# A change to a kernel

A Trainium2 kernel in raw Bass. Each change is traced through the code before it is run; then its result is given, and at the end why.

## The inputs

From the reference program:

~~~python
D_MODEL = 1024
BATCH = 1
SEQ = 256
DEPTH = 2
D_MIX = D_MODEL
D_ATTN = D_MIX // 2
D_CONV = D_MIX - D_ATTN
N_HEADS = 4
QK_NOPE = 128
QK_ROPE = 64
V_HEAD = D_ATTN // N_HEADS
Q_LORA = 256
KV_LORA = 128
CONV_WIDTH = 3
D_IN = Q_LORA + KV_LORA + QK_ROPE + 3 * D_CONV
ROPE_BASE = 10000.0
Q_BLOCK = 128
D_FF = 2816
N_EXPERTS = 8
TOP_K = 2
D_FF_EXPERT = 3584
N_DENSE = (DEPTH + 1) // 2
N_MOE = DEPTH // 2
RMS_EPS = 1e-6
LN_EPS = 1e-5
DEEPNORM_ALPHA = (2 * DEPTH) ** 0.25
DEEPNORM_BETA = (8 * DEPTH) ** -0.25
ADA_INIT_SCALE = 0.1
kernel_name = "hybrid_mla_shortconv_moe_deepnorm_adaln"
_drawn_inputs = setup_inputs
def setup_inputs(seed: int = 0) -> dict:
    key = jax.random.key(seed)
    ks = iter(jax.random.split(key, 32))
    nrm = lambda shape, std: jax.random.normal(next(ks), shape, jnp.float32) * std
    gain = lambda shape: 1.0 + nrm(shape, 0.01)
    L = DEPTH
    x = nrm((BATCH, SEQ, D_MODEL), 1.0)
    c = nrm((BATCH, D_MODEL), 1.0)
    positions = (jnp.arange(SEQ, dtype=jnp.int32)[None, :]
                 + jax.random.randint(next(ks), (BATCH, 1), 0, 1024, dtype=jnp.int32))
    b_ada = nrm((L, 6, D_MODEL), 0.01)
    b_ada = b_ada.at[:, 2].add(1.0).at[:, 5].add(1.0).reshape(L, 6 * D_MODEL)
    return {
        "x": x,
        "c": c,
        "positions": positions,
        "w_in": nrm((L, D_MODEL, D_IN), D_MODEL ** -0.5),
        "q_norm_g": gain((L, Q_LORA)),
        "kv_norm_g": gain((L, KV_LORA)),
        "w_uq": nrm((L, Q_LORA, N_HEADS * (QK_NOPE + QK_ROPE)), Q_LORA ** -0.5),
        "w_ukv": nrm((L, KV_LORA, N_HEADS * (QK_NOPE + V_HEAD)), KV_LORA ** -0.5),
        "conv_w": nrm((L, CONV_WIDTH, D_CONV), CONV_WIDTH ** -0.5),
        "mix_norm_g": gain((L, D_MIX)),
        "w_o": nrm((L, D_MIX, D_MODEL), D_MIX ** -0.5 * DEEPNORM_BETA),
        "w_ada": nrm((L, D_MODEL, 6 * D_MODEL), D_MODEL ** -0.5 * ADA_INIT_SCALE),
        "b_ada": b_ada,
        "ln1_g": gain((L, D_MODEL)),
        "ln1_b": nrm((L, D_MODEL), 0.01),
        "ln2_g": gain((L, D_MODEL)),
        "ln2_b": nrm((L, D_MODEL), 0.01),
        "ffn_w_gate": nrm((N_DENSE, D_MODEL, D_FF), D_MODEL ** -0.5),
        "ffn_w_up": nrm((N_DENSE, D_MODEL, D_FF), D_MODEL ** -0.5),
        "ffn_w_down": nrm((N_DENSE, D_FF, D_MODEL), D_FF ** -0.5 * DEEPNORM_BETA),
        "moe_router_w": nrm((N_MOE, D_MODEL, N_EXPERTS), D_MODEL ** -0.5),
        "moe_router_b": nrm((N_MOE, N_EXPERTS), 0.01),
        "moe_w_gate": nrm((N_MOE, N_EXPERTS, D_MODEL, D_FF_EXPERT), D_MODEL ** -0.5),
        "moe_w_up": nrm((N_MOE, N_EXPERTS, D_MODEL, D_FF_EXPERT), D_MODEL ** -0.5),
        "moe_w_down": nrm((N_MOE, N_EXPERTS, D_FF_EXPERT, D_MODEL), D_FF_EXPERT ** -0.5 * DEEPNORM_BETA),
    }
def setup_inputs(seed=0):
    import zlib
    import numpy as np
    out = dict(_drawn_inputs(seed))
    spreads = {}
    factors = {'q_norm_g': 6.894,
     'kv_norm_g': 8.0,
     'mix_norm_g': 8.0,
     'ln1_g': 2.713,
     'ln2_g': 3.415,
     'moe_router_b': 31.567,
     'ln2_b': 2.863}
    for name, (base, spread) in spreads.items():
        noise = np.random.default_rng([zlib.crc32(name.encode()), seed]).standard_normal(out[name].shape)
        drawn = base * np.exp(spread * noise) if base else spread * noise
        out[name] = __import__('jax').numpy.asarray(drawn.astype(out[name].dtype))
    for name, factor in factors.items():
        out[name] = (out[name] * factor).astype(out[name].dtype)
    return out
~~~

## The kernel

This version passes the check below. Parts that the changes do not touch are left out, as marked.

~~~python
from contextlib import ExitStack
import numpy as np
import concourse.bass as bass
from concourse import mybir
F32 = mybir.dt.float32
F32R = mybir.dt.float32r
I32 = mybir.dt.int32
ALU = mybir.AluOpType
ACT = mybir.ActivationFunctionType
AX_X = mybir.AxisListType.X
P = 128
D = 1024
KC = D // P
T = 256
TT = T // P
L = 2
HEADS, NOPE, ROPE, VH = 4, 128, 64, 128
# ... lines 18 to 20 left out
D_CONV = 512
CC = D_CONV // P
# ... lines 23 to 39 left out
UNIT = 1024
# ... lines 41 to 62 left out
BANK7 += [("ssq_conv", 1), ("ssq_attn", 1), ("ada", 1, 5, 0), ("ada", 1, 5, 1)]
ADA_ORDER = [("ada", l, n) for l in range(L) for n in range(2 * VECS)]
FF_ADA = [("ada", 0, 10), ("ada", 0, 11)] + [("ada", 1, n) for n in range(FF_STEPS - 2)]
# ... lines 66 to 70 left out
EARLY_AT = (0, 1, 5, 6)
HALVED = (2, 3, 4)
MIX_UNITS = 12
# ... lines 74 to 80 stand in the diff
        scale = 2.0 ** (bits - 1 - np.floor(np.log2(abs(rest))))
        part = float(np.floor(rest * scale) / scale)
        parts.append(part)
# ... lines 84 to 90 left out
def trunk(nc, a, out):
    with ExitStack() as ctx:
        def sb(name, shape, dt=F32, stack=ctx):
            return stack.enter_context(nc.sbuf_tensor(name, shape, dt))
        sems = {}
        def sem(name):
            sems[name] = ctx.enter_context(nc.semaphore(name))
            return sems[name]
        ps = ctx.enter_context(nc.psum_tensor("ps", [P, 8, 512], F32))
# ... lines 100 to 105 left out
        x_sb = sb("x_sb", [P, TT, D], stack=x_both)
        x_both.close()
        sb("x_first", [P, D])
        e_hi5 = sb("e_hi5", [P, D], F32R)
        yv = sb("yv", [P, TT, D])
        h_t = sb("h_t", [P, KC, T])
        ln_g = sb("ln_g", [P, D])
        ln_b = sb("ln_b", [P, D])
        gate1 = sb("gate1", [P, D])
        front = ExitStack()
        gate2 = sb("gate2", [P, D], stack=front)
        front.close()
        hx_hi0 = sb("hx_hi0", [P, KC // 2, T], F32R)
        ada_acc = sb("ada_acc", [P, 2, D])
        ada_bias = sb("ada_bias", [P, D])
        att_tmp = sb("att_tmp", [P, D], stack=front)
        front.close()
        hx_hi1 = sb("hx_hi1", [P, KC // 2, T], F32R)
        hx_lo0 = sb("hx_lo0", [P, KC // 2, T], F32R)
        ident = sb("ident", [P, P])
        sb("c_pad", [P, KC])
        ones = sb("ones", [P, P])
        causal = sb("causal", [P, P])
        before = sb("before", [P, P])
# ... lines 130 to 195 left out
        mix = ExitStack()
        zn = sb("zn", [P, TT, Q_LORA + KV_LORA], stack=mix)
        kr = sb("kr", [P, TT, 2, 2, ROPE], stack=mix)
        cq_t = sb("cq_t", [P, 2, T], stack=mix)
        ckv_t = sb("ckv_t", [P, T], stack=mix)
        kr_t = sb("kr_t", [P, 2, T], stack=mix)
        qr = sb("qr", [P, TT, HEADS, ROPE], stack=mix)
        qr_t = sb("qr_t", [P, 2, T], stack=mix)
        late = ExitStack()
        qn_t = sb("qn_t", [P, HEADS, T], stack=late)
        kn_t = sb("kn_t", [P, HEADS, T], stack=late)
        v_sb = sb("v_sb", [P, TT, HEADS * VH], stack=late)
# ... lines 208 to 220 stand in the diff
        bias_cols = cq_t[:, 1, 0:2 * KC].rearrange("p (v k) -> p v k", v=2)
        rp_k = cu[:, 0, 2:].rearrange("p (k t r) -> p k t r", k=4, t=TT)
        rp_q = h_t[:, 4:8, :].rearrange("p k (t h r) -> p k t h r", t=TT, h=HEADS)
        p0 = zn[:, :, :].rearrange("p t n -> p (t n)")[:, 0:HEADS * P].rearrange("p (h s) -> p h s", h=HEADS)
        p1, cv_t, a_t = gb_t, gc_t, cv
        p_t0, p_t1 = qn_t, kn_t[:, :, 0:P]
        sq = h_t[:, 0:CC, :]
        ff = ExitStack()
        sb("half_pad", [P, HALF_PAD], stack=ff)
        w_hi = sb("w_hi", [P, SRING, UNIT], F32R, ff)
# ... lines 231 to 260 left out
        unit_hi, unit_lo, unit_used = sem("unit_hi"), sem("unit_lo"), sem("unit_used")
        prm_loaded, x_loaded, ln_loaded, rt_loaded = (sem("prm_loaded"), [sem(f"x_loaded{h}") for h in range(2)],
# ... lines 263 to 268 stand in the diff
        c_ready, angles, trig_ready = sem("c_ready"), sem("angles"), sem("trig_ready")
        xn_ready, fold_ready = sem("xn_ready"), sem("fold_ready")
# ... lines 271 to 274 left out
        mix_hi, mix_lo, mix_used = sem("mix_hi"), sem("mix_lo"), sem("mix_used")
# ... lines 276 to 285 left out
        conv_folded, attn_folded = sem("conv_folded"), sem("attn_folded")
        conv_ready, conv_sq, conv_scaled = sem("conv_ready"), sem("conv_sq"), sem("conv_scaled")
        gstd_ready, grr_ready = sem("gstd_ready"), sem("grr_ready")
        yc_mm, yc_ready = sem("yc_mm"), sem("yc_ready")
        attn_mm, attn_sq, attn_scaled, ya_mm = sem("attn_mm"), sem("attn_sq"), sem("attn_scaled"), sem("ya_mm")
# ... lines 291 to 400 left out
        def slot_of(name):
            return raw[place_of[name]][:, :]
        def low_of(name):
            return low[place_of[name]][:, :]
        def wait_load(eng, name):
            eng.wait_ge(slot_full[place_of[name]], full_at[name])
# ... lines 407 to 436 left out
        def bank7(use):
            return BANK7.index(use)
        def prm_col(l, name, k=0, n=1):
            base = PRM_AT[name] + l * dict(SMALL)[name] + k
            return prm[:, base:base + n]
# ... lines 442 to 593 left out
        def _(act):
# ... lines 595 to 599 left out
            def ada_init(k):
                if k >= 2:
                    act.wait_ge(bank7_full, bank7(("ada", (k - 2) // VECS, (k - 2) % VECS,
                                                   ada_parts((k - 2) // VECS, (k - 2) % VECS) - 1)) + 1)
                if k in (3, 4):
                    wait_load(act, ("ada", 0, 2 * k))
                    act.activation(ada_acc[:, k % 2, :], slot_of(("ada", 0, 2 * k))[:, 0:D], ACT.Copy,
                                   scale=c_act[:, 0:1]).then_inc(ada_set, 1)
# ... lines 608 to 610 left out
                else:
                    act.activation(ada_acc[:, k % 2, :], ada_bias[:, :], ACT.Copy, scale=ident[:, k:k + 1]).then_inc(ada_set, 1)
            def drain_ada(l, vec, part=0, init=True):
                use = bank7(("ada", l, vec, part))
                act.wait_ge(bank7_full, use + 1)
                if vec in GATES:
                    act.activation((gate1 if vec == 2 else gate2)[:, part * 512:(part + 1) * 512], ps[:, 7, :],
                                   ACT.Copy).then_inc(bank7_free, 1)
                elif (l, vec) in TURNED:
                    row = {0: 0, 1: 1, 3: 2, 4: 3}[vec]
                    for c in range(4):
                        block = ps[:, 7, c * P:(c + 1) * P]
                        e = act.activation(block, block, ACT.Copy, accum_out=modc[:, l, row, 4 * part + c:4 * part + c + 1])
                    e.then_inc(bank7_free, 1)
                else:
                    row = {0: 0, 1: 1, 3: 2, 4: 3}[vec]
                    one = vec in (1, 4)
                    act.activation(modc[:, l, row, :], ps[:, 7, 0:KC], ACT.Identity,
                                   bias=ones[:, 0:1] if one else eps[:, 2:3]).then_inc(bank7_free, 1)
                k = l * VECS + vec
                if init and part == ada_parts(l, vec) - 1 and k + 2 < L * VECS and k + 2 not in (3, 4):
                    ada_init(k + 2)
            def modulate(v, l, row, last, t):
                act.wait_ge(fold_ready, v)
                shift, scale = modf[:, v, 0, :], modf[:, v, 1, :]
                tok = slice(t * P, (t + 1) * P)
                for c in range(KC) if t == 0 else ACT_C:
                    act.wait_ge(xt_mm, TT * KC * v + KC * t + (c | 3) + 1)
                    act.activation(h_t[:, c, tok], ps[:, XT_BANK[v][t] + c // 4, (c % 4) * P:(c % 4 + 1) * P], ACT.Identity,
                                   scale=scale[:, c:c + 1], bias=shift[:, c:c + 1]).then_inc(ht_ready, 1)
# ... lines 641 to 643 left out
            def ln_rows(k):
                if k >= 1:
                    act.wait_ge(x_ready, TT * k)
                for dst, src in ((ln_g, a[f"ln{k % 2 + 1}_g"]), (ln_b, a[f"ln{k % 2 + 1}_b"])):
                    act.dma_start(dst[:, :], src[k // 2:k // 2 + 1, :].to_broadcast([P, D])).then_inc(ln_loaded, 16)
            act.dma_start(c_rows, a["c"].rearrange("a (k p) -> (a k) p", p=P)).then_inc(c_loaded, 16)
            act.dma_start(bias_rows, a["b_ada"][0:1, 0:5 * D].rearrange("a (k p) -> (a k) p", p=P)).then_inc(rows_loaded, 16)
            act.dma_start(pos_rows, a["positions"].rearrange("a (t p) -> (a t) p", p=P)).then_inc(pos_loaded, 16)
            act.wait_ge(bias_zero, 1)
            act.dma_start(ada_bias[0:L * VECS, :], a["b_ada"].rearrange("l (v n) -> (l v) n", n=D)).then_inc(bias_loaded, 16)
# ... lines 654 to 665 left out
            def modulate_first(half):
                act.wait_ge(bank7_free, bank7(("ada", 0, half, 0)) + 1)
                for c in ((0, 1), (7,))[half]:
                    if half == 0:
                        act.wait_ge(xt_mm, TT * (c + 1))
                    act.activation(h_t[:, c, :], first_turned(c) if half == 0 else h_t[:, c, :], ACT.Identity,
                                   scale=modc[:, 0, 1, c:c + 1], bias=modc[:, 0, 0, c:c + 1]).then_inc(ht_ready, 1)
            def hold_second():
                act.wait_ge(xt_mm, TT * KC)
                act.activation(h_t[:, 4:8, :].rearrange("p c t -> p (c t)"), ps[:, 2:4, :].rearrange("p b n -> p (b n)"),
                               ACT.Copy).then_inc(xt_held, 1)
            def mixer(l):
# ... lines 678 to 684 left out
                def unit(n):
                    name, at, g = mix_weight(l, n)
                    if l == 0 and n in (0, 4):
                        act.wait_ge(half_full[(3, 4)[n // 4]], 16)
                    elif at == 0 or l == 0 and n in (2, 6):
                        wait_load(act, name)
# ... lines 691 to 696 stand in the diff
                        act.wait_ge(ht2_ready, (2, 5)[b])
                    elif b == 0:
                        act.wait_ge(ht_ready, HT[2 * l] + 12)
                    else:
                        act.wait_ge(ht2_ready, HT2[2 * l] + 4)
                    act.activation(hx_hi[b][:, :, :], h_t[:, 4 * b:4 * b + 4, :], ACT.Copy).then_inc(hx_hi_ready, 1)
# ... lines 703 to 705 left out
                if l == 0:
                    unit(4)
                    hold_second()
                    act.wait_ge(bank7_full, bank7("params") + 1)
                    act.activation(prm[:, :], ps[:, 7, 0:PRM], ACT.Copy).then_inc(bank7_free, 1)
# ... lines 711 to 729 left out
                act.activation(rms[:, 1, :], ssq[:, 1, :], ACT.Sqrt, scale=1.0 / KV_LORA, bias=eps[:, 0:1]).then_inc(rms_ready, 1)
# ... lines 731 to 735 left out
                act.wait_ge(mix_used, mix_count(l, 3))
                act.activation(gb_t[:, :, :].rearrange("p c t -> p (c t)"), ps[:, 0:2, :].rearrange("p b n -> p (b n)"),
                               ACT.Copy).then_inc(gb_ready, 1)
                for n in range(8 if l == 0 else 6, 9):
                    unit(n)
                act.wait_ge(mix_used, MIX_UNITS * l + 8)
                act.activation(gc_t[:, :, :].rearrange("p c t -> p (c t)"), ps[:, 2:4, :].rearrange("p b n -> p (b n)"),
                               ACT.Copy).then_inc(gc_ready, 1)
# ... lines 744 to 746 left out
                for k in range(2):
                    act.activation(cq_t[:, k, :], ps[:, 4, k * T:(k + 1) * T], ACT.Copy, scale=prm_col(l, "q_norm_g", k))
                act.activation(ckv_t[:, :], ps[:, 5, 0:T], ACT.Copy, scale=prm_col(l, "kv_norm_g"))
# ... lines 750 to 755 stand in the diff
                if l == 0:
                    ada_init(3)
                    drain_ada(0, 2, 0)
                else:
                    drain_ada(1, 4, 0)
                act.wait_ge(cu_ready, l + 1)
# ... lines 762 to 767 stand in the diff
                if l == 0:
                    drain_ada(0, 2, 1)
                else:
                    drain_ada(1, 4, 1)
                act.wait_ge(kn_mm, l + 1)
                act.activation(kn_t[:, :, :].rearrange("p c t -> p (c t)"), ps[:, 4:6, :].rearrange("p b n -> p (b n)"),
                               ACT.Copy).then_inc(kn_ready, 1)
# ... lines 775 to 784 stand in the diff
                    for h in range(HEADS):
                        e = act.activation(p[:, h, :], p[:, h, :], ACT.Exp, scale=SCALE, bias=nmx[:, t, h:h + 1],
# ... lines 787 to 790 left out
                act.wait_ge(bank7_full, bank7(("ssq_conv", l)) + 1)
                act.activation(gstd[:, 0, :], ps[:, 7, 0:TT], ACT.Sqrt, scale=1.0 / D_CONV,
                               bias=eps[:, 0:1]).then_inc(bank7_free, 1)
                def conv_rows(t, half, bank):
                    return act.activation(yv[:, t, half * 512:(half + 1) * 512], ps[:, bank, :], ACT.Copy,
                                          scale=grr[:, 0, t:t + 1])
# ... lines 797 to 803 left out
                act.activation(p_t0[:, :, 0:P], ps[:, 2, :].rearrange("p (h q) -> p h q", h=HEADS), ACT.Copy).then_inc(pt_ready, 1)
                act.wait_ge(pt_mm, 3 * l + 3)
                act.activation(p_t1[:, :, :], ps[:, 5, :].rearrange("p (h q) -> p h q", h=HEADS), ACT.Copy).then_inc(pt_ready, 1)
                if l == 0:
                    drain_ada(0, 3, 0)
                act.wait_ge(yc_mm, 3 * l + 2)
                conv_rows(1, 0, 3).then_inc(yc_ready, 1)
                if l == 0:
                    drain_ada(0, 3, 1, False)
                for b in range(2):
# ... lines 814 to 819 stand in the diff
                act.activation(gstd[:, 1, :], ps[:, 7, 0:TT], ACT.Sqrt, scale=1.0 / 512,
                               bias=eps[:, 0:1]).then_inc(bank7_free, 1)
                if l == 0:
                    ada_init(5)
                    drain_ada(0, 4, 0)
                    drain_ada(0, 4, 1)
# ... lines 826 to 828 left out
            def moe_hi(i, k):
# ... lines 830 to 833 left out
                act.activation(e_hi[k % ERING], raw[moe_slot(m)][:, (k % 4) * UNIT:(k % 4 + 1) * UNIT],
                               ACT.Copy).then_inc(unit_hi, 1)
# ... lines 836 to 843 left out
            def ff_hid(s):
# ... lines 845 to 848 left out
                act.activation(dst.rearrange("p (f n) -> p f n", f=4), hid, ACT.Copy).then_inc(hid_hi_ready, 1)
            def ff_unit(name, lo, u):
# ... lines 851 to 854 left out
                act.activation(f_hi[u % ERING], slot_of(name)[:, lo:lo + UNIT], ACT.Copy).then_inc(unit_hi, 1)
            def drain_ff_ada(i):
                l, n = FF_ADA[i][1:]
                for part in range(ada_parts(l, n // 2)):
                    drain_ada(l, n // 2, part)
# ... lines 860 to 864 left out
            act.activation(h_hi[:, 0:4, :], h_t[:, 0:4, :], ACT.Copy).then_inc(h_hi_ready, 1)
            act.wait_ge(ht2_ready, HT2[1] + 4)
            act.activation(h_hi[:, 4:8, :], h_t[:, 4:8, :], ACT.Copy).then_inc(h_hi_ready, 1)
# ... lines 868 to 897 left out
            drain_ada(1, 5, 0)
            moe_hi(0, 5)
            modulate(3, 1, 2, None, 1)
            drain_ada(1, 5, 1)
# ... lines 902 to 906 left out
            def gathered(i):
                act.wait_ge(xg_mm, i + 4)
                for c in range(KC // 2):
                    e = act.activation(xg[:, c, :], ps[:, 5, c * P:(c + 1) * P], ACT.Identity,
                                       scale=modf[:, 3, 1, c:c + 1], bias=modf[:, 3, 0, c:c + 1])
                e.then_inc(xg_ready, 1)
                act.wait_ge(xg_ready, i + 2)
                act.activation(xg_hi[:, 0:KC // 2, :], xg[:, 0:KC // 2, :], ACT.Copy).then_inc(xg_hi_ready, 1)
            for n, (k, bank) in enumerate(((0, FIRST_BANKS[0]), (2, FIRST_BANKS[2]))):
                act.wait_ge(xg_mm, k + 1)
                for c in (2 * k, 2 * k + 1):
                    e = act.activation(xg[:, c, :], ps[:, bank, (c % 2) * P:(c % 2 + 1) * P], ACT.Identity,
                                       scale=modf[:, 3, 1, c:c + 1], bias=modf[:, 3, 0, c:c + 1])
                e.then_inc(xg_ready, 1)
                act.wait_ge(xg_ready, n + 1)
                act.activation(xg_hi[:, 2 * k:2 * k + 2, :], xg[:, 2 * k:2 * k + 2, :], ACT.Copy).then_inc(xg_hi_ready, 1)
            def turned(i, part):
                act.wait_ge(xg_mm, i + 4)
                for c in range(4 * part, 4 * part + 4):
                    e = act.activation(xg[:, c, :], ps[:, 5 + c // 4, (c % 4) * P:(c % 4 + 1) * P], ACT.Identity,
                                       scale=modf[:, 3, 1, c:c + 1], bias=modf[:, 3, 0, c:c + 1])
# ... lines 928 to 1009 left out
        def _(dve):
# ... lines 1011 to 1042 left out
            def ada(l, n):
                ada_part(l, n, 0, 4)
            def modulate_first(half):
                use, cols = bank7(("ada", 0, half, 0)), slice(4 * half, 4 * half + 4)
# ... lines 1047 to 1058 left out
            def modulate(v, l, row, last, t):
                shift, scale = modf[:, v, 0, :], modf[:, v, 1, :]
                tok = slice(t * P, (t + 1) * P)
                for c in DVE_C:
                    dve.wait_ge(xt_mm, TT * KC * v + KC * t + (c | 3) + 1)
                    dve.tensor_scalar(h_t[:, c, tok], ps[:, XT_BANK[v][t] + c // 4, (c % 4) * P:(c % 4 + 1) * P],
                                      scale[:, c:c + 1], shift[:, c:c + 1], ALU.mult, ALU.add).then_inc(ht2_ready, 1)
            def fold(v):
                l, row, name = v // 2, 2 * (v % 2), ("ln1", "ln2")[(v - 1) % 2]
                vec = (1, 4)[v % 2]
                dve.wait_ge(bank7_free, bank7(("ada", l, vec, ada_parts(l, vec) - 1)) + 1)
                scale = modc[:, l, row + 1, :]
# ... lines 1071 to 1083 left out
            def normalise(k, t):
# ... lines 1085 to 1088 left out
                dve.tensor_scalar(y, y, meanvar[:, t, 0:1], rstd[:, t:t + 1], ALU.subtract, ALU.mult).then_inc(xn_ready, 1)
# ... lines 1090 to 1132 left out
            def mixer(l, behind):
                if l == 0:
                    modulate_first(0)
                def unit(n):
                    name, at, g = mix_weight(l, n)
                    dve.wait_ge(mix_hi, g + 1)
                    dve.tensor_tensor(low_of(name)[:, at:at + UNIT], slot_of(name)[:, at:at + UNIT],
                                      w_mix[:, g % MRING, :].bitcast(F32), ALU.subtract).then_inc(mix_lo, 1)
                def halve(b):
                    dve.wait_ge(hx_hi_ready, 2 * l + b + 1)
                    dve.tensor_tensor(hx_lo[b][:, :, :], h_t[:, 4 * b:4 * b + 4, :], hx_hi[b][:, :, :].bitcast(F32),
                                      ALU.subtract).then_inc(hx_lo_ready, 1)
                first = [(n, c) for n in MIX_FIRST[l] for c in range(4)]
                late = [(n, c) for n in MIX_LATE[l] for c in range(4)]
                if l == 0:
                    first = late = [(n, c) for n, c in first + late if n not in SCALED_FIRST or c > 0]
                def sums(todo, n):
                    for _ in range(n):
                        v, c = todo.pop(0)
                        ada_part(l, v, c, c + 1)
# ... lines 1153 to 1155 left out
                if l == 0:
# ... lines 1157 to 1162 left out
                    ada(0, 3)
                    modulate_first(1)
                halve(1)
                unit(2)
                unit(3)
                if l == 0:
# ... lines 1169 to 1175 stand in the diff
                    dve.tensor_scalar(zn[:, t, 0:Q_LORA], ps[:, 4 + t, 0:Q_LORA], rrms[:, 0, t:t + 1], None, ALU.mult)
                    dve.tensor_scalar(zn[:, t, Q_LORA:], ps[:, 4 + t, Q_LORA:Q_LORA + KV_LORA],
                                      rrms[:, 1, t:t + 1], None, ALU.mult)
                if l == 0:
                    dve.wait_ge(trig_ready, 1)
                k0 = Q_LORA + KV_LORA
                link(dve.memset(kr[:, :, :, :, :], 0.0))
                link(rotate(kr[:, :, 0, 0, 0:HALF], kr[:, :, 0, 0, HALF:], ps[:, 4:6, k0:k0 + HALF],
# ... lines 1184 to 1198 stand in the diff
                                  ALU.mult).then_inc(cu_ready, 1)
                dve.wait_ge(qr_mm, l + 1)
                q = ps[:, 6, :].rearrange("p (t h r) -> p t h r", t=TT, h=HEADS)
                for t in range(TT):
                    cos = trig[:, 0, t:t + 1, :].to_broadcast([P, HEADS, HALF])
                    sin = trig[:, 1, t:t + 1, :].to_broadcast([P, HEADS, HALF])
                    ins = rotate(qr[:, t, :, 0:HALF], qr[:, t, :, HALF:], q[:, t, :, 0:HALF], q[:, t, :, HALF:],
                                 cos, sin, [rp_q[:, k, t] for k in range(4)])
                ins.then_inc(qr_ready, 1)
                dve.wait_ge(tap_ready, l + 1)
                for j in (1, 0):
                    for c in range(CC):
# ... lines 1211 to 1229 stand in the diff
                link(dve.tensor_tensor(p1[:, :, P:T], s1[:, :, P:T], mask, ALU.add))
                link(dve.tensor_reduce(mx[:, 1, :], p1[:, :, :], AX_X, ALU.max))
                dve.tensor_scalar(nmx[:, 1, :], mx[:, 1, :], -SCALE, None, ALU.mult).then_inc(max_ready, 1)
                for t in range(TT):
# ... lines 1234 to 1236 left out
                    for h in range(HEADS):
# ... lines 1238 to 1241 left out
                dve.wait_ge(bank7_free, bank7(("ssq_conv", l)) + 1)
                dve.reciprocal(grr[:, 0, :], gstd[:, 0, :]).then_inc(grr_ready, 1)
                sums(late, 1)
                dve.wait_ge(pt_mm, 3 * l + 2)
                dve.tensor_copy(p_t0[:, :, P:T], ps[:, 4, :].rearrange("p (h q) -> p h q", h=HEADS)).then_inc(pt_ready, 1)
# ... lines 1247 to 1251 left out
                    dve.wait_ge(x_ready, TT * 2 * l)
                else:
# ... lines 1254 to 1267 stand in the diff
                    conv_part(1)
                dve.wait_ge(bank7_free, bank7(("ssq_attn", l)) + 1)
# ... lines 1270 to 1293 left out
            def ff_unit(name, lo, u):
                dve.wait_ge(unit_hi, u + 1)
                dve.tensor_tensor(low_of(name)[:, lo:lo + UNIT], slot_of(name)[:, lo:lo + UNIT],
                                  f_hi[u % ERING].bitcast(F32), ALU.subtract).then_inc(unit_lo, 1)
# ... lines 1298 to 1301 left out
            def hidden_lo(n, value, hi=hid_hi[:, :], lo=hid_lo[:, :]):
                dve.wait_ge(hid_hi_ready, n + 1)
                dve.tensor_tensor(lo.rearrange("p (f n) -> p f n", f=4), value, hi.bitcast(F32).rearrange("p (f n) -> p f n", f=4),
                                  ALU.subtract).then_inc(hid_lo_ready, 1)
            turn_counts()
            mixer(0, lambda t: None)
            for half in range(2):
                c0 = slice(4 * half, 4 * half + 4)
                dve.wait_ge(h_hi_ready, half + 1)
                dve.tensor_tensor(h_lo[:, c0, :], h_t[:, c0, :], h_hi[:, c0, :].bitcast(F32),
                                  ALU.subtract).then_inc(h_lo_ready, 1)
# ... lines 1313 to 1318 left out
            sums = [(name[1], name[2], c) for name in FF_ADA for c in range(4)]
# ... lines 1320 to 1344 left out
            dve.wait_ge(bank7_free, bank7(("ada", 0, 5, 1)) + 1)
# ... lines 1346 to 1359 left out
            def moe_lo(i, k):
# ... lines 1361 to 1363 left out
                dve.tensor_tensor(low[moe_slot(m)][:, part], raw[moe_slot(m)][:, part],
                                  e_hi[k % ERING].bitcast(F32), ALU.subtract).then_inc(unit_lo, 1)
# ... lines 1366 to 1623 left out
        def _(pe):
            def use_bank7(use):
                k = bank7(use)
                if k >= 1:
                    pe.wait_ge(bank7_free, k)
            def ada(l, vec, part=0):
# ... lines 1630 to 1691 left out
            def three(o, x_hi, x_lo, hi, lo, first, last):
                pe.matmul(o, x_lo, hi, start=first, stop=False, skip_group_check=True)
                pe.matmul(o, x_hi, lo, start=False, stop=False, skip_group_check=True)
                return pe.matmul(o, x_hi, hi, start=False, stop=last, skip_group_check=True)
            def mixer(l):
# ... lines 1697 to 1712 left out
                def channels(first, bank, ks=range(4)):
                    for k in ks:
# ... lines 1715 to 1725 left out
                        m.then_inc(mix_used, 1)
                if l == 0:
# ... lines 1728 to 1732 left out
                    pe.transpose(ps[:, 7, 0:PRM], prm_rows[:, :], ident[0:PRM, 0:PRM]).then_inc(bank7_full, 1)
# ... lines 1734 to 1802 left out
                for t in range(TT):
                    keys = P * (t + 1)
                    for h in range(HEADS):
                        o = ps[:, 2, h * P:(h + 1) * P] if t == 0 else ps[:, 4 + h // 2, (h % 2) * T:(h % 2 + 1) * T]
                        pe.matmul(o, qn_t[:, h, t * P:(t + 1) * P], kn_t[:, h, 0:keys], start=True, stop=False)
# ... lines 1808 to 1829 stand in the diff
                        m = pe.transpose(ps[:, bank, h * P:(h + 1) * P], (p0, p1)[t][:, h, s * P:(s + 1) * P], ident[:, :])
                    m.then_inc(pt_mm, 1)
                if l == 0:
                    ada(0, 3, 0)
                conv_rows(1, 0, 3).then_inc(yc_mm, 1)
                if l == 0:
                    ada(0, 3, 1)
                pe.wait_ge(pt_ready, 3 * (l + 1))
                pe.wait_ge(yc_ready, 3 * l + 1)
                for h in range(HEADS):
                    bank, o = h // 2, (h % 2) * T
                    pe.matmul(ps[:, bank, o:o + T], v_sb[:, 0, h * VH:(h + 1) * VH], p_t0[:, h, :], start=True, stop=False)
                    m = pe.matmul(ps[:, bank, o + P:o + T], v_sb[:, 1, h * VH:(h + 1) * VH], p_t1[:, h, :], start=False, stop=True)
# ... lines 1843 to 1853 stand in the diff
                for t in range(TT):
                    for half in range(2):
                        if t == 1 and half == 1:
                            pe.wait_ge(yc_ready, 3 * l + 2)
                        for c in range(4):
                            if t == 1 and half == 1 and c == 2:
                                turn_input(2 * l + 1, 0)
# ... lines 1861 to 1866 stand in the diff
            def ff_first(t, what):
                w = slot_of(("gu", 0))[:, what * 2048:(what + 1) * 2048].rearrange("p (c n) -> p c n", c=KC)
# ... lines 1869 to 1874 left out
            def ff_rows(s, what, bank):
# ... lines 1876 to 1960 left out
            pe.matmul(ps[:, 0, 64 + 2 * E:64 + 3 * E], ones[:, :], chosen[:, 1, :], start=False, stop=True).then_inc(place_mm, 1)
# ... lines 1962 to 2103 left out
~~~

## The check

Each version is built for the chip and then run in the instruction-level simulator with its race detector on. The run must end, and the outputs must be finite and agree with the reference within bounds. A version can fail by a data race, a semaphore race, a deadlock, NaN or inf, wrong values, a read of memory that it has not written, or a refusal by the build. The simulator fills memory that was never written with NaN and refuses most reads of bytes that still belong to an earlier tile.

## Change 1, to the kernel above

~~~diff
--- before.py
+++ after.py
@@ -74,7 +74,7 @@
 MIX_ORDER = ((0, 1, 4, 5, 2, 3, 6, 7, 8, 9, 10, 11), tuple(range(12)))
 MRING = 3
 SCALED_FIRST = (6, 8)
-MIX_FIRST, MIX_LATE = ((4, 5, 6), (9,)), ((7, 8, 9), (10, 11))
+MIX_FIRST, MIX_LATE = ((4, 5, 6), (9, 10)), ((7, 8, 9), (11,))
 def split2pi():
     parts, rest = [], TWO_PI
     for bits in (8, 9, 9):
@@ -208,13 +208,18 @@
         late.close()
         w_mix = sb("w_mix", [P, MRING, UNIT], F32R, mix)
         gb_t = sb("gb_t", [P, CC, T], stack=mix)
-        gc_t = sb("gc_t", [P, CC, T], stack=mix)
+        gc_t = sb("gc_t", [P, CC, T], stack=late)
+        late.close()
+        cv_hi = sb("cv_hi", [P, CC, T], F32R, mix)
         cv = sb("cv", [P, CC, T], stack=late)
         late.close()
         hx_lo1 = sb("hx_lo1", [P, KC // 2, T], F32R, mix)
-        cu = sb("cu", [P, CC, T + 2], stack=mix)
+        cu = sb("cu", [P, CC, T + 2], stack=late)
+        late.close()
+        cv_lo = sb("cv_lo", [P, CC, T + 2], F32R, mix)
         mix.close()
         hx_hi, hx_lo = (hx_hi0, hx_hi1), (hx_lo0, hx_lo1)
+        oc_hi = [e_hi5[:, :]] + [b[:, :, :].rearrange("p c t -> p (c t)") for b in (hx_hi0, hx_lo0, hx_hi1)]
         c_rows, bias_rows = cq_t[0:KC, 0, 0:P], cq_t[0:5 * KC, 0, P:2 * P]
         pos_rows, pos_row_f = cq_t[0:TT, 1, P:2 * P].bitcast(I32), ckv_t[0:TT, 0:P]
         bias_late = ring_pad[:, 0:2 * KC].rearrange("p (v k) -> p v k", v=2)
@@ -263,6 +268,7 @@
                                                       sem("ln_loaded"), sem("rt_loaded"))
         c_turned, rows_loaded, rows_turned, pos_cast = sem("c_turned"), sem("rows_loaded"), sem("rows_turned"), sem("pos_cast")
         tap_ready = sem("tap_ready")
+        oc_hi_ready, oc_lo_ready, conv_lo = sem("oc_hi_ready"), sem("oc_lo_ready"), sem("conv_lo")
         const_order, consts = sem("const_order"), sem("consts")
         dve_order, act_order, pool_order = sem("dve_order"), sem("act_order"), sem("pool_order")
         bank7_full, bank7_free = sem("bank7_full"), sem("bank7_free")
@@ -691,6 +697,12 @@
                     if g >= MIX_UNITS * l + MRING:
                         act.wait_ge(mix_used, g - MRING + 1)
                     act.activation(w_mix[:, g % MRING, :], slot_of(name)[:, at:at + UNIT], ACT.Copy).then_inc(mix_hi, 1)
+                def oc_unit(c):
+                    if c == 0:
+                        wait_load(act, ("oc", l))
+                    else:
+                        act.wait_ge(mix_used, MIX_UNITS * l + (0, 10, 10, 12)[c])
+                    act.activation(oc_hi[c], slot_of(("oc", l))[:, c * UNIT:(c + 1) * UNIT], ACT.Copy).then_inc(oc_hi_ready, 1)
                 def halve(b):
                     if l == 0:
                         act.wait_ge(ht_ready, (2, 3)[b])
@@ -750,6 +762,9 @@
                 act.activation(kr_t[:, :, :].rearrange("p a t -> p (a t)"), ps[:, 6, :], ACT.Copy).then_inc(znt_ready, 1)
                 unit(11)
                 ln_rows(2 * l)
+                if l == 1:
+                    for c in range(3):
+                        oc_unit(c)
                 if l == 0:
                     act.dma_start(router_w[:, :, :], a["moe_router_w"][0].rearrange("(c p) e -> p c e", p=P)).then_inc(rt_loaded, 16)
                     act.dma_start(router_b[:, :], a["moe_router_b"]).then_inc(rt_loaded, 16)
@@ -762,6 +777,8 @@
                 for c in range(CC):
                     e = act.activation(cv[:, c, :], cu[:, c, 2:], ACT.Copy, scale=prm_col(l, "conv_w", 2 * CC + c))
                 e.then_inc(tap_ready, 1)
+                if l == 1:
+                    oc_unit(3)
                 act.wait_ge(qn_mm, l + 1)
                 act.activation(qn_t[:, :, :].rearrange("p c t -> p (c t)"), ps[:, 2:4, :].rearrange("p b n -> p (b n)"),
                                ACT.Copy).then_inc(qn_ready, 1)
@@ -775,10 +792,16 @@
                 act.wait_ge(v_mm, l + 1)
                 act.activation(v_sb[:, :, :], ps[:, 0:2, :], ACT.Copy).then_inc(v_ready, 1)
                 act.wait_ge(conv_ready, l + 1)
-                act.activation(sq[:, :, :], cv[:, :, :], ACT.Square).then_inc(conv_sq, 1)
-                for c in range(CC):
-                    e = act.activation(cv_t[:, c, :], cv[:, c, :], ACT.Copy, scale=prm_col(l, "mix_norm_g", 4 + c))
-                e.then_inc(conv_scaled, 1)
+                if l == 0:
+                    act.activation(sq[:, :, :], cv[:, :, :], ACT.Square).then_inc(conv_sq, 1)
+                    for c in range(CC):
+                        e = act.activation(cv_t[:, c, :], cv[:, c, :], ACT.Copy, scale=prm_col(l, "mix_norm_g", 4 + c))
+                    e.then_inc(conv_scaled, 1)
+                else:
+                    for c in range(CC):
+                        act.activation(cv_hi[:, c, :], cv[:, c, :], ACT.Copy,
+                                       scale=prm_col(l, "mix_norm_g", 4 + c)).then_inc(conv_scaled, 1)
+                    act.activation(sq[:, :, :], cv[:, :, :], ACT.Square).then_inc(conv_sq, 1)
                 for t in range(TT):
                     act.wait_ge(max_ready, TT * l + t + 1)
                     p = p0 if t == 0 else p1
@@ -814,6 +837,13 @@
                     act.wait_ge(attn_mm, 2 * l + b + 1)
                     act.activation(sq[:, 2 * b:2 * b + 2, :], ps[:, b, :].rearrange("p (h q) -> p h q", h=2),
                                    ACT.Square).then_inc(attn_sq, 1)
+                    if l == 1:
+                        act.wait_ge(conv_lo, CC)
+                        for h in (2 * b, 2 * b + 1):
+                            e = act.activation(a_t[:, h, :], ps[:, b, (h % 2) * T:(h % 2 + 1) * T], ACT.Copy,
+                                               scale=prm_col(l, "mix_norm_g", h))
+                        if b == 1:
+                            e.then_inc(attn_scaled, 1)
                 act.wait_ge(yc_mm, 3 * l + 3)
                 conv_rows(1, 1, 6).then_inc(yc_ready, 1)
                 act.wait_ge(bank7_full, bank7(("ssq_attn", l)) + 1)
@@ -1169,7 +1199,9 @@
                     unit(6)
                     sums(first, 1)
                 else:
+                    sums(first, 2)
                     unit(4)
+                    sums(first, 1)
                 dve.wait_ge(rms_ready, l + 1)
                 link(dve.reciprocal(rrms[:, :, :], rms[:, :, :]))
                 for t in range(TT):
@@ -1184,15 +1216,23 @@
                             ps[:, 4:6, k0 + HALF:k0 + ROPE], trig[:, 0], trig[:, 1], [rp_k[:, k] for k in range(4)]))
                 dve.tensor_copy(kr[:, :, 1, 1, :], kr[:, :, 0, 0, :]).then_inc(zn_ready, 1)
                 for n in range(7 if l == 0 else 5, MIX_UNITS):
-                    if l == 1 and n == 9:
+                    if l == 1 and n in (8, 9):
                         sums(first, 1)
                     unit(n)
                     if l == 0:
                         sums(first, (2, 1, 1, 2, 6)[n - 7])
                     elif n >= 9:
-                        sums(first, 1)
+                        sums(first, 1 if n < 11 else len(first))
                     elif n in (5, 8):
                         residual(1, n // 3 - 1)
+                def oc_low(c):
+                    cols = slice(c * UNIT, (c + 1) * UNIT)
+                    dve.wait_ge(oc_hi_ready, c + 1)
+                    dve.tensor_tensor(low_of(("oc", l))[:, cols], slot_of(("oc", l))[:, cols], oc_hi[c].bitcast(F32),
+                                      ALU.subtract).then_inc(oc_lo_ready, 1)
+                if l == 1:
+                    for c in range(3):
+                        oc_low(c)
                 dve.wait_ge(mix_used, MIX_UNITS * (l + 1))
                 dve.wait_ge(gc_ready, l + 1)
                 dve.tensor_tensor(cu[:, :, 2:], ps[:, 0:2, :].rearrange("p b (c t) -> p (b c) t", c=2), gc_t[:, :, :],
@@ -1211,19 +1251,28 @@
                         dve.scalar_tensor_tensor(cv[:, c, :], cu[:, c, j:j + T], prm_col(l, "conv_w", j * CC + c),
                                                  cv[:, c, :], ALU.mult, ALU.add).then_inc(dve_order, 1)
                     count[0] += CC
+                    if j == 1 and l == 1:
+                        oc_low(3)
                     if j == 1:
                         dve.wait_ge(qrt_mm, l + 1)
                         dve.tensor_copy(qr_t[:, :, :].rearrange("p c t -> p (c t)"), ps[:, 6, :]).then_inc(qrt_ready, 1)
                     dve.wait_ge(dve_order, count[0])
                 dve.wait_ge(gb_ready, l + 1)
                 dve.tensor_tensor(cv[:, :, :], cv[:, :, :], gb_t[:, :, :], ALU.mult).then_inc(conv_ready, 1)
-                sums(late, 1)
+                if l == 0:
+                    sums(late, 1)
+                else:
+                    for c in range(CC):
+                        dve.wait_ge(conv_scaled, c + 2)
+                        dve.scalar_tensor_tensor(cv_lo[:, c, 0:T], cv[:, c, :], prm_col(l, "mix_norm_g", 4 + c),
+                                                 cv_hi[:, c, :].bitcast(F32), ALU.mult, ALU.subtract).then_inc(conv_lo, 1)
                 dve.wait_ge(score_mm, TT * l + 1)
                 mask = causal[:, :].rearrange("p (a s) -> p a s", a=1).to_broadcast([P, HEADS, P])
                 link(dve.tensor_tensor(p0[:, :, :], ps[:, 2, :].rearrange("p (h s) -> p h s", h=HEADS), mask, ALU.add))
                 link(dve.tensor_reduce(mx[:, 0, :], p0[:, :, :], AX_X, ALU.max))
                 dve.tensor_scalar(nmx[:, 0, :], mx[:, 0, :], -SCALE, None, ALU.mult).then_inc(max_ready, 1)
-                sums(late, 1)
+                if l == 0:
+                    sums(late, 1)
                 dve.wait_ge(score_mm, TT * l + 2)
                 s1 = ps[:, 4:6, :].rearrange("p b (h s) -> p (b h) s", h=2)
                 dve.tensor_copy(p1[:, :, 0:P], s1[:, :, 0:P])
@@ -1254,14 +1303,15 @@
                     dve.wait_ge(x_loaded[0], 16)
                     dve.wait_ge(x_loaded[1], 16)
                 dve.wait_ge(bank7_free, bank7(("ada", l, 2, 1)) + 1)
-                sums(late, 4)
-                dve.wait_ge(conv_sq, l + 1)
-                for h in range(HEADS):
-                    if h % 2 == 0:
-                        dve.wait_ge(attn_sq, 2 * l + h // 2 + 1)
-                    ins = dve.tensor_scalar(a_t[:, h, :], ps[:, h // 2, (h % 2) * T:(h % 2 + 1) * T],
-                                            prm_col(l, "mix_norm_g", h), None, ALU.mult)
-                ins.then_inc(attn_scaled, 1)
+                sums(late, min(4, len(late)))
+                if l == 0:
+                    dve.wait_ge(conv_sq, l + 1)
+                    for h in range(HEADS):
+                        if h % 2 == 0:
+                            dve.wait_ge(attn_sq, 2 * l + h // 2 + 1)
+                        ins = dve.tensor_scalar(a_t[:, h, :], ps[:, h // 2, (h % 2) * T:(h % 2 + 1) * T],
+                                                prm_col(l, "mix_norm_g", h), None, ALU.mult)
+                    ins.then_inc(attn_scaled, 1)
                 sums(late, len(late))
                 if l == 1:
                     conv_part(0)
@@ -1808,22 +1858,34 @@
                         m = pe.matmul(o, qr_t[:, h // 2, t * P:(t + 1) * P], kr_t[:, h % 2, 0:keys],
                                       start=False, stop=True)
                     m.then_inc(score_mm, 1)
-                pe.wait_ge(conv_folded, l + 1)
-                use_bank7(("ssq_conv", l))
-                for t in range(TT):
-                    m = pe.matmul(ps[:, 7, t:t + 1], sq[:, 0, t * P:(t + 1) * P], ones[:, 0:1], start=True, stop=True)
-                m.then_inc(bank7_full, 1)
-                pe.wait_ge(conv_scaled, l + 1)
+                def squares(folded, use):
+                    pe.wait_ge(folded, l + 1)
+                    use_bank7((use, l))
+                    for t in range(TT):
+                        m = pe.matmul(ps[:, 7, t:t + 1], sq[:, 0, t * P:(t + 1) * P], ones[:, 0:1], start=True, stop=True)
+                    m.then_inc(bank7_full, 1)
+                if l == 0:
+                    squares(conv_folded, "ssq_conv")
+                    pe.wait_ge(conv_scaled, 1)
                 pe.wait_ge(v_ready, l + 1)
                 wait_load(pe, ("oc", l))
                 oc = slot_of(("oc", l)).rearrange("p (c n) -> p c n", c=4)
+                oc_lo = low_of(("oc", l)).rearrange("p (c n) -> p c n", c=4)
                 def conv_rows(t, half, bank):
+                    cols, tok = slice(half * 512, (half + 1) * 512), slice(t * P, (t + 1) * P)
                     for c in range(CC):
-                        m = pe.matmul(ps[:, bank, :], cv_t[:, c, t * P:(t + 1) * P], oc[:, c, half * 512:(half + 1) * 512],
-                                      start=(c == 0), stop=(c == CC - 1))
+                        if l == 0:
+                            m = pe.matmul(ps[:, bank, :], cv_t[:, c, tok], oc[:, c, cols], start=(c == 0), stop=(c == CC - 1))
+                        else:
+                            pe.wait_ge(oc_lo_ready, c + 1)
+                            pe.wait_ge(conv_lo, c + 1)
+                            m = three(ps[:, bank, :], cv_hi[:, c, tok], cv_lo[:, c, tok], oc_hi[c][:, cols], oc_lo[:, c, cols],
+                                      c == 0, c == CC - 1)
                     return m
                 conv_rows(0, 0, 0)
                 conv_rows(0, 1, 1).then_inc(yc_mm, 1)
+                if l == 1:
+                    squares(conv_folded, "ssq_conv")
                 for t, bank, s in ((0, 2, 0), (1, 4, 0), (1, 5, 1)):
                     pe.wait_ge(prob_ready, TT * l + t + 1)
                     for h in range(HEADS):
@@ -1843,11 +1905,8 @@
                     if h % 2 == 1:
                         m.then_inc(attn_mm, 1)
                 conv_rows(1, 1, 6).then_inc(yc_mm, 1)
-                pe.wait_ge(attn_folded, l + 1)
-                use_bank7(("ssq_attn", l))
-                for t in range(TT):
-                    m = pe.matmul(ps[:, 7, t:t + 1], sq[:, 0, t * P:(t + 1) * P], ones[:, 0:1], start=True, stop=True)
-                m.then_inc(bank7_full, 1)
+                if l == 0:
+                    squares(attn_folded, "ssq_attn")
                 pe.wait_ge(attn_scaled, l + 1)
                 wait_load(pe, ("oa", l))
                 oa = slot_of(("oa", l)).rearrange("p (c n) -> p c n", c=4)
@@ -1861,6 +1920,8 @@
                             m = pe.matmul(ps[:, (4, 2)[t] + half, :], a_t[:, c, t * P:(t + 1) * P],
                                           oa[:, c, half * 512:(half + 1) * 512], start=(c == 0), stop=(c == 3))
                         m.then_inc(ya_mm, 1)
+                        if l == 1 and (t, half) == (0, 0):
+                            squares(attn_folded, "ssq_attn")
                         if t == 0 and l == 0:
                             ada(0, 4, half)
             mixer(0)
~~~

### Trace

1. Hunks in order.
   - `MIX_FIRST`/`MIX_LATE`: ada half 10 of layer 1 moves to the early list.
   - Allocation: `cv_hi` goes on the bytes of `gc_t`, `cv_lo` on those of `cu`. `oc_hi` names `e_hi5`, `hx_hi0`, `hx_lo0`, `hx_hi1`.
   - Semaphores `oc_hi_ready`, `oc_lo_ready`, `conv_lo` are added.
   - ACT: `oc_unit` is defined. Layer 1 calls it for 0 to 2 after `ln_rows(2 * l)`, and for 3 after the tap.
   - ACT: `cv_hi` replaces `cv_t` in layer 1, and ACT writes `a_t` there.
   - DVE: `sums` counts move; `oc_low` is added; `cv_lo` is made; layer 0 alone keeps the `a_t` scaling.
   - PE: `squares` helper, three-pass `conv_rows` in layer 1, moved squares.

2. `sums` counts in layer 1. `first` has 8 parts, (9, c) and (10, c). The calls take 2, 1, then 1 before n=8, 1 before n=9, 1 after n=9, 1 after n=10 and `len(first)` = 1 after n=11. The total is 8 and the list is never popped empty. `late` has 4 parts, and `min(4, len(late))` takes what is left of them. Half 10 belongs to vector 5, k=11, accumulator 1, which `drain_ada` initialises on draining k=9. The loads that feed it are in left-out lines.

3. Is `cv_hi` free when written? It lies on `gc_t`. The last reader of `gc_t` is the DVE product into `cu`, ahead of `conv_ready`, and ACT waits `conv_ready >= 2`. Layer 0's PE reads of `cv_t` lie a layer back. This closes.

4. `conv_scaled` is 1 after layer 0. Layer 1 adds one per c, so the values are 2, 3, 4, 5. DVE waits `c + 2`: c=0 needs 2, c=1 needs 3, c=3 needs 5. Each is met exactly by its own chunk. `conv_lo` rises 1 to 4 and PE waits `c + 1`. A PE read of `cv_hi[:, c]` follows DVE's read of it, which follows ACT's write. Closed.

5. Is `cu` still read when `cv_lo` lands on it? The ACT tap signals `tap_ready`, and DVE waits for it. The DVE taps j=1 and j=0 end with `dve.wait_ge(dve_order, count[0])`. Then comes `cv *= gb_t`, then `cv_lo`. `cv_lo` overwrites the pad columns 0 and 1 only in the last layer. Closed.

6. `a_t` is `cv`. ACT writes it in layer 1 after `conv_lo >= 4`, so the DVE reads of `cv` are done. ACT's own square of `cv` came before its `bank7_full` wait for `ssq_conv`, which follows that square through `conv_sq` and `conv_folded`. It reads banks 0 and 1 after `attn_mm` 3 and 4. At b=0 PE may be filling bank 1 while ACT reads bank 0: different banks. `attn_scaled` gets 1 in layer 0 and 1 in layer 1 at b=1, and PE waits 2. Closed.

7. Are the MRING and `hx` reuses ordered? `oc_unit(1)` and `(2)` wait `mix_used >= 22`, `oc_unit(3)` waits 24. A unit is 1024 columns, two 512-wide chunks. Units 8 and 9 then cover chunks 0 to 3 of `hx_hi0`/`hx_lo0`, and 10 and 11 cover `hx_hi1`. PE's unit order stands partly in left-out lines, but the counts agree. `unit(11)` is issued by ACT before the wait for 22, and DVE's units 9 to 11 precede `oc_low`, so no cycle shows.

8. Bank 7: in layer 1 `ssq_conv` now follows `conv_rows(0, 1, 1)`. ACT waits for it after the exps, and PE needs no yc drain before it. `ssq_attn` follows the first `ya_mm` in bank 4, whose operands ACT has already made. The list order ssq_conv, ssq_attn, ada 5 is kept. `sq` is rewritten only after `attn_mm`, which PE issues after the conv squares. Closed.

9. `att_tmp` shares bytes with `hx_hi1`, now `oc_hi[3]`, read by PE until `yc_mm` 6. ACT waits `yc_mm >= 3 * l + 3` before draining ssq_attn, and DVE waits that drain. A use after that is ordered. The body of `conv_part` is left out. `gate2` shares `hx_hi0` and is next written by `drain_ada(1, 5, 0)`, behind the same ACT wait.

10. `e_hi5`: whose bytes are these? The printed lines are `x_sb = sb("x_sb", [P, TT, D], stack=x_both)`, `x_both.close()`, `sb("x_first", [P, D])`, `e_hi5 = sb("e_hi5", [P, D], F32R)`. `x_sb` is 2 × 4096 = 8192 bytes per partition. After the close, `x_first` takes the first 4096 and `e_hi5` the second 4096, provided `x_both` holds only `x_sb`. An earlier tenant would have to be 8 KiB for the two not to overlap at all. So `e_hi5` is `x_sb[:, 1, :]`, tokens 128 to 255.

11. Is `x_sb[:, 1, :]` live in layer 1's mixer? `conv_rows` on ACT writes all four halves of `yv`, so the residual input cannot wait in `yv`. DVE runs `residual(1, 0)` at n=5 and `residual(1, 1)` at n=8, and later waits `x_ready` for `TT * 2 * l` = 4 ahead of the mixer's residual. The only printed buffer declared `[P, TT, D]` besides `yv` is `x_sb`. The bodies of `residual` and `conv_part` are left out, but this is the likely reading.

12. When does ACT overwrite it? `ln_rows(2)` waits `x_ready >= 4`, so the layer's input is complete. Then `oc_unit(0)` waits only for the oc load and copies 1024 rounded weights into `e_hi5`. The residual input of tokens 128 to 255 is gone before the later DVE read. Before the change the shown first write of `e_hi5` is `moe_hi(0, 5)`, after the mixer, when `x_sb` is spent.

13. Would the race detector object first? ACT's write follows `x_ready`. DVE waits `oc_hi_ready >= 1` in `oc_low(0)` before its later reads. PE's last read of `oc_hi[0]` comes before `yc_mm` 6. The accesses are ordered; only the content is wrong. The weights are finite, so no NaN follows. The layer norm after the sum would keep it finite too.

14. Weighing: counts, rounded splits and the bank order close. The alias of `e_hi5` with the second tile of `x_sb` is met on every schedule, and half the tokens would get weights in place of alpha-scaled input. The residual uncertainty is the left-out bodies and low-slot reuse for oc. The forecast is finite wrong values.

Verdict before the run: it gives wrong values (chance of passing: 27 in 100).

### Result

The version read memory that it had not written, or went out of bounds.

~~~text
RuntimeError: Attempt to read data for sbuf tensor x_sb (id: 21) accessed memory that's potentially conflicting with
  - e_hi5 (line 94, 
~~~

## Trying a fix

Steps 10 to 12 already found this fault. The message's `x_sb` (id: 21) is the refused read and `e_hi5` the conflicting tensor; it is cut after `(line 94, `, where 94 belongs to `e_hi5`. The repair needs other bytes for `oc_hi[0]`; those of `yv[:, 1, :]` likely fall idle after `x_ready` 4.

~~~diff
--- before.py
+++ after.py
@@ -108,4 +108,8 @@
         sb("x_first", [P, D])
         e_hi5 = sb("e_hi5", [P, D], F32R)
+        y_rows = ExitStack()
+        sb("y_first", [P, D], stack=y_rows)
+        y_hi = sb("y_hi", [P, D], F32R, y_rows)
+        y_rows.close()
         yv = sb("yv", [P, TT, D])
         h_t = sb("h_t", [P, KC, T])
@@ -220,5 +224,5 @@
         mix.close()
         hx_hi, hx_lo = (hx_hi0, hx_hi1), (hx_lo0, hx_lo1)
-        oc_hi = [e_hi5[:, :]] + [b[:, :, :].rearrange("p c t -> p (c t)") for b in (hx_hi0, hx_lo0, hx_hi1)]
+        oc_hi = [y_hi[:, :]] + [b[:, :, :].rearrange("p c t -> p (c t)") for b in (hx_hi0, hx_lo0, hx_hi1)]
         c_rows, bias_rows = cq_t[0:KC, 0, 0:P], cq_t[0:5 * KC, 0, P:2 * P]
         pos_rows, pos_row_f = cq_t[0:TT, 1, P:2 * P].bitcast(I32), ckv_t[0:TT, 0:P]
~~~

`x_sb` stays intact. ACT writes `y_hi` after `x_ready` 4. It overwrites columns 0 to 511 only after `yc_mm` 5, when `conv_rows(0, 0, 0)` and `conv_rows(1, 0, 3)` have read them, and columns 512 to 1023 after `yc_mm` 6. No space is added. The risks are a left-out late read of `yv[:, 1, :]`, and a second fault in the order of the low halves or of bank 7 that the first one hid. A pass is somewhat more likely than not. Chance of passing: 66 in 100.

The patched version passed the check.

The run confirms the patched version in the simulator; it was not run on a chip. The patch cures the fault: the weights leave the bytes of `x_sb`. It adds no wait and gives up no printed overlap or part of the change. That `yv[:, 1, :]` is idle after `x_ready` 4 was a guess at left-out lines; the pass agrees with it. No hunk was tested alone.

## Why change 1 failed

The deciding rule comes from the check as stated: most reads through one tensor of bytes last written through another are refused, whatever the semaphores order. Before the change no printed line of layer 1's mixer wrote `e_hi5`, and `conv_rows` read the oc weights directly from their slot. A chip would be harmed: the refused read would return oc weights in place of what `x_sb` held, by the trace's reading the layer's input.

The trace in hindsight. Steps 10 to 12 reached the cause; the class came out wrong in step 13. "The accesses are ordered; only the content is wrong" put the alias to the race detector alone. The check as stated also refuses most reads of bytes that belong to another tile, this one too, so the run stops at the read, before any output is compared.

The ordering claim in step 13 also rests on left-out lines: `ln_rows(2)` waits for `x_ready` 4, but the increments of `x_ready` and the body of `residual` are not printed. The patched version relies on that same wait for the bytes of `yv[:, 1, :]`, and it passed with the race detector on.

Step 12's "the shown first write of `e_hi5` is `moe_hi(0, 5)`" is unsupported: the printed lines do not say which slot of `e_hi` is `e_hi5`. Step 11's "all four halves of `yv`" is unsupported too: the printed calls of ACT's `conv_rows` write only the two halves of `yv[:, 1, :]`.

To carry over. When a change gives an existing buffer an earlier use, add up which closed-stack tensor shares its bytes and find that tensor's reads after the new write. If such a read comes before those bytes are written again through its own tensor, expect this checker to refuse it as another tensor's memory, even when semaphores order the accesses. In the patched version ACT writes each half of `yv[:, 1, :]` anew after the last use of those columns of `y_hi`, so later reads of it are allowed.
